# A change to a kernel

A Trainium2 kernel in raw Bass. Each change is traced through the code before it is run; then its result is given, and at the end why.

## The inputs

From the reference program:

~~~python
D_MODEL = 1024
BATCH = 1
SEQ = 512
DEPTH = 1
HEAD_DIM = 64
DIL_CONFIGS = ((128, 1), (512, 4), (2048, 16))
N_DIL_GROUPS = 3
DIL_HEADS = 4
DIL_WIDTH = DIL_HEADS * HEAD_DIM
MOBA_HEADS = 8
MOBA_WIDTH = MOBA_HEADS * HEAD_DIM
MOBA_BLOCK = 256
MOBA_TOPK = 3
MOBA_QCHUNK = 16
RMS_EPS = 1e-6
NEG_INF = -1e30
SPLIT_SIZES = (N_DIL_GROUPS * 3 * DIL_WIDTH, DIL_WIDTH, 3 * MOBA_WIDTH, MOBA_WIDTH, D_MODEL, D_MODEL)
IN_COLS = N_DIL_GROUPS * 3 * DIL_WIDTH + DIL_WIDTH + 4 * MOBA_WIDTH + 2 * D_MODEL
kernel_name = 'hybrid_dilated_moba_gated'
_drawn_inputs = setup_inputs
def setup_inputs(seed: int = 0) -> dict:
    key = jax.random.key(seed)
    ks = jax.random.split(key, 8)
    x = jax.random.normal(ks[0], (BATCH, SEQ, D_MODEL), jnp.float32)
    norm_g = 1.0 + 0.05 * jax.random.normal(ks[1], (DEPTH, D_MODEL), jnp.float32)
    w_in = jax.random.normal(ks[2], (DEPTH, D_MODEL, IN_COLS), jnp.float32) * D_MODEL ** -0.5
    b_merge = 0.1 * jax.random.normal(ks[3], (DEPTH, 2 * D_MODEL), jnp.float32)
    w_pa = jax.random.normal(ks[4], (DEPTH, DIL_WIDTH, D_MODEL), jnp.float32) * DIL_WIDTH ** -0.5
    w_pb = jax.random.normal(ks[5], (DEPTH, MOBA_WIDTH, D_MODEL), jnp.float32) * MOBA_WIDTH ** -0.5
    w_out = jax.random.normal(ks[6], (DEPTH, D_MODEL, D_MODEL), jnp.float32) * D_MODEL ** -0.5
    final_g = 1.0 + 0.05 * jax.random.normal(ks[7], (D_MODEL,), jnp.float32)
    return {'x': x, 'norm_g': norm_g, 'w_in': w_in, 'b_merge': b_merge,
            'w_pa': w_pa, 'w_pb': w_pb, 'w_out': w_out, 'final_g': final_g}
def setup_inputs(seed=0):
    import zlib
    import numpy as np
    out = dict(_drawn_inputs(seed))
    spreads = {}
    factors = {'norm_g': 3.942, 'b_merge': 8.0}
    for name, (base, spread) in spreads.items():
        noise = np.random.default_rng([zlib.crc32(name.encode()), seed]).standard_normal(out[name].shape)
        drawn = base * np.exp(spread * noise) if base else spread * noise
        out[name] = jnp.asarray(drawn.astype(out[name].dtype))
    for name, factor in factors.items():
        out[name] = (out[name] * factor).astype(out[name].dtype)
    return out
~~~

## The kernel

This version passes the check below. Parts that the changes do not touch are left out, as marked.

~~~python
from contextlib import ExitStack
import concourse.bass as bass
from concourse import mybir
import numpy as np
F32 = mybir.dt.float32
F32R = mybir.dt.float32r
I32 = mybir.dt.int32
ALU = mybir.AluOpType
ACT = mybir.ActivationFunctionType
AX = mybir.AxisListType
P = 128
SEQ = 512
D = 1024
TT = SEQ // P
KT_D = D // P
HD = 64
HU = 4
UW = HU * HD
EPS = 1e-6
BIG = 1e32
BAND, QUAD, HEX, FULL = range(4)
UNITS = [BAND, QUAD, HEX, FULL, FULL]
NU = len(UNITS)
NH = NU * HU
NDIL = 3
DIL = [1, 4, 16]
C_A = NDIL * 3 * UW
C_ZA = C_A
C_B = C_ZA + UW
C_ZB = C_B + 3 * 2 * UW
C_RA = C_ZB + 2 * UW
C_RB = C_RA + D
def slopes(n):
    return [float(np.float32(2.0 ** (-8.0 * (i + 1) / n))) for i in range(n)]
SLOPE = slopes(NDIL * HU) + slopes(2 * HU)
CHUNKS = []
# ... lines 37 to 43 left out
ND = D // P
for j in range(ND // 2):
    CHUNKS += [("ra", C_RA + 256 * j), ("rb", C_RB + 256 * j), ("y", 256 * j)]
NS = 2 * len(CHUNKS)
OUT_AT = len(CHUNKS) - 3
LOADS = [("w", c) for c in range(OUT_AT)] + [("out", 0), ("out", 1)] + \
        [("w", c) for c in range(OUT_AT, len(CHUNKS))] + [("out", 2), ("out", 3)]
NRAW = 3
WARM = 14
NRING = 4
LOAD_OF = {item: n for n, item in enumerate(LOADS)}
def step_kind(n):
    return CHUNKS[n // 2][0]
def pbank(n):
    return n % 2
def puse(n):
    return sum(1 for m in range(n) if m % 2 == n % 2 and step_kind(m) != "y")
def ysteps(n):
    return sum(1 for m in range(n) if step_kind(m) == "y")
def fills(kind):
    if kind == FULL:
        return [(0, P * (i + 1), [(i, 0, 0, P * (i + 1))]) for i in range(TT)]
    if kind == BAND:
        return [(P, 512, [(0, P, 0, P), (1, 256, 0, 256)]),
                (0, 512, [(2, 0, P, 256), (3, 256, 2 * P, 256)])]
    return [(0, 512, [(i, P * i, P * i, P) for i in range(TT)])]
def prow(kind):
    if kind == FULL:
        return [(P * i * (i + 1) // 2, P * (i + 1)) for i in range(TT)]
    if kind == BAND:
        return [(P, P), (256, 256), (512, 256), (768, 256)]
    return [(P * i, P) for i in range(TT)]
def pfill(kind, f):
    if kind == FULL:
        return P * f * (f + 1) // 2
    return 512 * f
def blocks(kind):
    out = []
    for i, (at, n) in enumerate(prow(kind)):
        for b in range(n // P):
            kt = b if kind == FULL else (i - n // P + 1 + b if kind == BAND else i)
            out.append((i, kt, at + P * b))
    return out
def minima(kind):
    if kind == FULL:
        return [(i, 1, i) for i in range(TT)]
    if kind == BAND:
        return [(0, 1, 0), (1, 1, 0), (2, 2, 1)]
    return [(0, TT, 0)]
class Head:
    pass
HEADS = []
# ... lines 96 to 105 left out
def scores_slot(h):
    return 6 * (h // HU + 1) + h % HU
SCORES = {scores_slot(h): h for h in range(NH)}
TURNS = {scores_slot(h) + 1: h for h in range(NH)}
VALUES = {scores_slot(h) + 2: h for h in range(NH)}
MISC = []
COEF = scores_slot(NDIL * HU - 1) + 3
# ... lines 113 to 115 left out
GATED_A = {NZ0 + 2: 0, NZ0 + 3: 1}
GATED_B = {NZ0 + 3 + c: c for c in range(4)}
GATED = [("a", 0), ("a", 1), ("b", 0), ("b", 1), ("b", 2), ("b", 3)]
assert COEF + 7 < NZ0 + 2
def gated_in(slot):
    return [n for n, (w, c) in enumerate(GATED)
            if (GATED_A if w == "a" else GATED_B).get(slot) == c]
def hybrid_layer_program(nc, x, norm_g, w_in, b_merge, w_pa, w_pb, w_out, final_g, out):
    stats_dram = nc.dram_tensor("stats_by_position", (SEQ, NDIL * 8), F32, kind="Internal").ap()
    top = ExitStack()
    with top:
        def sb(name, shape, dt, stack=top):
            return stack.enter_context(nc.sbuf_tensor(name, shape, dt))
        def sem(name):
            return top.enter_context(nc.semaphore(name))
        raw = sb("raw", [P, NRAW, 2048], F32)
        w_hi = sb("w_hi", [P, NRING, 1024], F32R)
        w_lo = sb("w_lo", [P, NRING, 1024], F32R)
        gat_hi = sb("gat_hi", [P, 6, SEQ], F32R)
        gat_lo = sb("gat_lo", [P, 6, SEQ], F32R)
        fg = sb("fg", [P, D], F32)
        d_full = sb("d_full", [P, 512], F32)
        d_band = sb("d_band", [P, 512], F32)
        d_quad = sb("d_quad", [P, P], F32)
        d_hex = sb("d_hex", [P, P], F32)
        ident = sb("ident", [P, P], F32)
        vecs = sb("vecs", [24, P], F32)
        gb = sb("gb", [P, 24], F32)
        hbias = sb("hbias", [P, 16], F32)
        ss = sb("ss", [P, 16], F32)
        unread = sb("unread", [P, 1], F32)
        var = sb("var", [P, 8], F32)
        rvar = sb("rvar", [P, 8], F32)
        rstd = sb("rstd", [P, 8], F32)
        hstack = ExitStack()
        hT_hi = sb("hT_hi", [P, KT_D, SEQ], F32R, hstack)
        hT_lo = sb("hT_lo", [P, KT_D, SEQ], F32R, hstack)
        xstack = ExitStack()
        xs = sb("xs", [P, TT, D], F32, xstack)
        squares = sb("squares", [P, TT, D], F32, xstack)
        xstack.close()
        astack = ExitStack()
        probs = sb("probs", [P, 2, 1280], F32, astack)
        KTs = sb("KTs", [P, 2, 2, SEQ], F32, astack)
        QTs = sb("QTs", [P, 2, 2, SEQ], F32, astack)
        Vs = sb("Vs", [P, 2, TT, UW], F32, astack)
        probsT = sb("probsT", [P, 2, 1280], F32, astack)
        o_dil = sb("o_dil", [P, NDIL, TT, UW], F32, astack)
        o_full = sb("o_full", [P, TT, 2 * UW], F32, astack)
        zf = sb("zf", [P, 6, SEQ], F32, astack)
        dil_T = sb("dil_T", [P, 2, SEQ], F32, astack)
        stats = sb("stats", [P, TT, NDIL * 8], F32, astack)
        stats3 = sb("stats3", [P, NDIL * TT, NDIL, 8], F32, astack)
# ... lines 169 to 181 left out
        wo_b_lo = sb("wo_b_lo", [P, 3, D], F32R)
        res = sb("res", [P, 2, D], F32)
        gate = sb("gate", [P, 4, SEQ], F32)
        wo_a_hi = sb("wo_a_hi", [P, 5, D], F32R)
        wo_a_lo = sb("wo_a_lo", [P, 5, D], F32R)
        mrg_hi = sb("mrg_hi", [P, ND, SEQ], F32R)
        mrg_lo = sb("mrg_lo", [P, ND, SEQ], F32R)
        ysum = sb("ysum", [P, 2, SEQ], F32)
        ps = top.enter_context(nc.psum_tensor("ps", [P, 8, 512], F32))
        def ybank(n):
            return SB if ysteps(n) % 2 == 0 else TB
        SB, TB, PVB, MB = 2, 4, 6, 7
        OUT_BANKS = [6, 7, 0, 1, 2, 3, 4, 5]
# ... lines 195 to 203 left out
        dve_chain = sem("dve_chain")
        var_ready = sem("var_ready")
        rstd_ready = sem("rstd_ready")
        x_scaled = sem("x_scaled")
        vecs_turned = sem("vecs_turned")
        gb_ready = sem("gb_ready")
        x_turned = sem("x_turned")
        hT_hi_ready = sem("hT_hi_ready")
        hT_lo_ready = sem("hT_lo_ready")
        hi_ready = sem("hi_ready")
        lo_ready = sem("lo_ready")
# ... lines 215 to 227 left out
        valued = sem("valued")
        values_taken = sem("values_taken")
        stats_out = sem("stats_out")
        stats_in = sem("stats_in")
        gdif_ready = sem("gdif_ready")
        gexp_ready = sem("gexp_ready")
        o_scaled = sem("o_scaled")
        dil_gated = sem("dil_gated")
        gated_hi = sem("gated_hi")
        gated_lo = sem("gated_lo")
        y_taken = sem("y_taken")
        merged = sem("merged")
        mrg_hi_ready = sem("mrg_hi_ready")
        mrg_lo_ready = sem("mrg_lo_ready")
        out_ready = sem("out_ready")
        res_in = [sem(f"res_in{i}") for i in range(2)]
        res_added = sem("res_added")
        res_squared = sem("res_squared")
        out_var = sem("out_var")
        out_rstd = sem("out_rstd")
        out_done = sem("out_done")
        stored = [sem(f"stored{i}") for i in range(2)]
        w_in_t = w_in.rearrange("(k p) c -> p k c", p=P)
        w_pa_t = w_pa.rearrange("(k p) c -> p k c", p=P)
        w_pb_t = w_pb.rearrange("(k p) c -> p k c", p=P)
        w_out_t = w_out.rearrange("(k p) c -> p k c", p=P)
        x_t = x.rearrange("b (n p) d -> p (b n) d", p=P)
        out_t = out.rearrange("b (n p) d -> p (b n) d", p=P)
        def raw_waits(item, half=0):
            if item == ("w", 0):
                return first_half_in[half], 16
            n = LOAD_OF[item]
            count = 0
            for m in range(n % NRAW, n + 1, NRAW):
                k, c = LOADS[m]
                count += 0 if m == 0 else 32 if k == "w" and CHUNKS[c][0] == "y" else 16
            return raw_in[n % NRAW], count
        def halves_before(n):
            return (2 * sum(1 for k, _ in LOADS[:n + 1] if k == "w"),
                    2 * sum(1 for k, _ in LOADS[:n + 1] if k == "out"))
        def raw_half(n):
            slot = LOAD_OF[("w", n // 2)] % NRAW
            kt = 6 if step_kind(n) == "y" else KT_D
            return raw[:, slot, 0:kt * 256].rearrange("p (k c) -> p k c", k=kt)[:, :, P * (n % 2):P * (n % 2) + P], kt
        def ring(t, n, kt):
            return t[:, n % NRING, 0:kt * P].rearrange("p (k c) -> p k c", k=kt)
        def raw_out(k):
            return raw[:, LOAD_OF[("out", k // 2)] % NRAW, D * (k % 2):D * (k % 2) + D]
        def wo(part, k):
            a, b = (wo_a_hi, wo_b_hi) if part == "hi" else (wo_a_lo, wo_b_lo)
            return a[:, k, :] if k < 5 else b[:, k - 5, :]
        def pair_ring(t, n):
            at = n // 2 * 2 % NRING
            return t[:, at:at + 2, :]
        def rows_of(kind, t, i):
            if kind in (QUAD, HEX):
                return t.rearrange("p (i r) -> p r i", r=TT)[:, i, :]
            return t[:, P * i:P * i + P]
        def residue_order(kind, t):
            return t if kind in (BAND, FULL) else t.rearrange("p (i r) -> p r i", r=TT)
        def residue_major(kind, t):
            return t if kind in (BAND, FULL) else t.rearrange("p (r i) -> p r i", r=TT)
        def nmin(h, i, n=1):
            if h.unit < NDIL:
                return stats[:, i:i + n, 8 * h.unit + h.local]
            return fmin[:, h.n - NDIL * HU, i:i + n]
        def psum_den(h, i):
            if h.unit < NDIL:
                return stats[:, i, 8 * h.unit + HU + h.local:8 * h.unit + HU + h.local + 1]
            return fsum[:, h.n - NDIL * HU, i:i + 1]
        def turn_taken_wait(eng, fill):
            eng.wait_ge(turn_taken[fill % 2], fill // 2 + 1)
        def proj_taken_wait(eng, n):
            eng.wait_ge(proj_taken[pbank(n)], puse(n) + 1)
        block = top.enter_context(nc.Block())
        @block.sync
        def _(sp):
            for i in range(TT):
                sp.dma_start(xs[:, i, :], x_t[:, i, :]).then_inc(x_in[i], 16)
            for n, (k, c) in enumerate(LOADS):
                if n >= NRAW:
                    ring_n, out_n = halves_before(n - NRAW)
                    sp.wait_ge(hi_ready, ring_n)
                    sp.wait_ge(lo_ready, ring_n)
                    if out_n:
                        sp.wait_ge(wo_hi_ready, out_n)
                        sp.wait_ge(wo_lo_ready, out_n)
                slot, s = raw[:, n % NRAW, :], raw_in[n % NRAW]
                if k == "out":
                    sp.dma_start(slot.rearrange("p (k c) -> p k c", k=2), w_out_t[:, 2 * c:2 * c + 2, :]).then_inc(s, 16)
                elif CHUNKS[c][0] == "y":
                    at = CHUNKS[c][1]
                    dst = slot[:, 0:6 * 256].rearrange("p (k c) -> p k c", k=6)
                    sp.dma_start(dst[:, 0:2, :], w_pa_t[:, :, at:at + 256]).then_inc(s, 16)
                    sp.dma_start(dst[:, 2:6, :], w_pb_t[:, :, at:at + 256]).then_inc(s, 16)
                else:
                    at = CHUNKS[c][1]
                    dst = slot.rearrange("p (k c) -> p k c", k=KT_D)
                    if n == 0:
                        sp.dma_start(dst[:, :, 0:P], w_in_t[:, :, at:at + P]).then_inc(first_half_in[0], 16)
                        sp.dma_start(dst[:, :, P:256], w_in_t[:, :, at + P:at + 256]).then_inc(first_half_in[1], 16)
                    else:
                        sp.dma_start(dst, w_in_t[:, :, at:at + 256]).then_inc(s, 16)
                if n == 3:
                    sp.dma_start(fg[:, :], final_g.partition_broadcast(P)).then_inc(fg_in, 16)
            sp.wait_ge(projected, NS - 2)
            for i in range(2):
                sp.dma_start(res[:, i, :], x_t[:, i, :]).then_inc(res_in[i], 16)
            for i in range(TT):
                sp.wait_ge(out_done, i + 1)
                sp.dma_start(out_t[:, i, :], res[:, i % 2, :]).then_inc(stored[i % 2], 16)
                if i + 2 < TT:
                    sp.wait_ge(stored[i % 2], 16)
                    sp.dma_start(res[:, i % 2, :], x_t[:, i + 2, :]).then_inc(res_in[i % 2], 16)
            for i in range(2):
                sp.wait_ge(stored[i], 32)
        @block.gpsimd
        def _(pool):
            steps = [0]
            def link(ins):
                ins.then_inc(const_step, 1)
                steps[0] += 1
                pool.wait_ge(const_step, steps[0])
            link(nc.gpsimd.memset(ident[:], 0.0))
            nc.gpsimd.affine_select(out=ident[:], in_=ident[:], compare_op=ALU.not_equal, fill=1.0, base=0,
                                    pattern=[[-1, P]], channel_multiplier=1).then_inc(consts_ready, 1)
            pool.wait_ge(consts_ready, 1)
            def lows(n):
                pool.wait_ge(hi_ready, n + 1)
                s, count = raw_waits(("w", n // 2), n % 2)
                pool.wait_ge(s, count)
                if n >= NRING:
                    pool.wait_ge(projected, n - 2)
                src, kt = raw_half(n)
                nc.gpsimd.tensor_tensor(ring(w_lo, n, kt), src, ring(w_hi, n, kt).bitcast(F32),
                                        ALU.subtract).then_inc(lo_ready, 1)
            link(nc.gpsimd.iota(d_full[:], [[-1, 512]], base=384, channel_multiplier=1,
                                allow_small_or_imprecise_dtypes=True))
            link(nc.gpsimd.affine_select(out=d_full[:], in_=d_full[:], compare_op=ALU.is_ge, fill=BIG, base=384,
                                         pattern=[[-1, 512]], channel_multiplier=1))
            band = d_band[:].rearrange("p (a c) -> p a c", a=2)
            link(nc.gpsimd.iota(band, [[0, 2], [-1, 256]], base=P, channel_multiplier=1,
                                allow_small_or_imprecise_dtypes=True))
            link(nc.gpsimd.affine_select(out=band, in_=band, compare_op=ALU.is_ge, fill=BIG, base=P,
                                         pattern=[[0, 2], [-1, 256]], channel_multiplier=1))
            link(nc.gpsimd.affine_select(out=band, in_=band, compare_op=ALU.is_ge, fill=BIG, base=0,
                                         pattern=[[0, 2], [1, 256]], channel_multiplier=-1))
            link(nc.gpsimd.iota(d_quad[:], [[-4, P]], base=0, channel_multiplier=4,
                                allow_small_or_imprecise_dtypes=True))
            link(nc.gpsimd.affine_select(out=d_quad[:], in_=d_quad[:], compare_op=ALU.is_ge, fill=BIG, base=0,
                                         pattern=[[-1, P]], channel_multiplier=1))
            nc.gpsimd.iota(d_hex[:].bitcast(I32), [[-1, P]], base=0, channel_multiplier=1).then_inc(consts_ready, 1)
            pool.wait_ge(consts_ready, 2)
            pool.wait_ge(hi_ready, 1)
            pool.wait_ge(first_half_in[1], 16)
            src, kt = raw_half(1)
            nc.gpsimd.tensor_copy(ring(w_hi, 1, kt), src).then_inc(hi_ready, 1)
            pool.wait_ge(lo_ready, 1)
            for n in range(1, NS):
                lows(n)
        @block.tensor
        def _(pe):
            pe.wait_ge(consts_ready, 1)
            for _ in range(WARM):
                pe.matmul(ps[:, 0, 0:P], ident[:, :], ident[:, :], start=True, stop=True)
            for i in range(TT):
                pe.wait_ge(x_scaled, i + 1)
                for k in range(KT_D):
                    last = pe.transpose(ps[:, k, P * i:P * i + P], xs[:, i, P * k:P * k + P], ident[:, :])
                last.then_inc(x_turned, 1)
                if i == 1:
                    pe.wait_ge(vec_in, 32)
                    pe.transpose(ps[:, 7, SEQ - 24:SEQ], vecs[:, :], ident[0:24, 0:24]).then_inc(vecs_turned, 1)
                if i == 2:
                    pe.wait_ge(gb_ready, 1)
            def weights_wait(n):
                pe.wait_ge(hi_ready, n + 1)
                pe.wait_ge(lo_ready, n + 1)
            def term(out, k, kts, wh, wl, hh, hl):
                pe.matmul(out, wh, hh, start=(k == 0), stop=False)
                pe.matmul(out, wh, hl, start=False, stop=False)
                return pe.matmul(out, wl, hh, start=False, stop=(k == kts - 1))
            def step_pieces(n):
                kind = step_kind(n)
                def start():
                    weights_wait(n)
                    if kind == "v":
                        weights_wait(n // 2 * 2 + 1)
                    if kind == "y":
                        if ysteps(n) == 0:
                            pe.wait_ge(gated_hi, 6)
                            pe.wait_ge(gated_lo, 6)
                            pe.wait_ge(masked, _s)
                            turn_taken_wait(pe, _t - 1)
                            turn_taken_wait(pe, _t - 2)
                        if ysteps(n) >= 2:
                            pe.wait_ge(y_taken, ysteps(n) - 1)
                    elif puse(n):
                        pe.wait_ge(proj_taken[pbank(n)], puse(n))
                def column_tile(k):
                    if n < 2:
                        pe.wait_ge(hT_lo_ready, max(k, n) + 1)
                    last = term(ps[:, pbank(n), :], k, KT_D, ring(w_hi, n, KT_D)[:, k, :],
                                ring(w_lo, n, KT_D)[:, k, :], hT_hi[:, k, :], hT_lo[:, k, :])
                    if k == KT_D - 1:
                        last.then_inc(projected, 1)
                def value_rows(i, ks):
                    kind_u = UNITS[n // 6]
                    t = 2 * (n % 2) + i
                    for k in ks:
                        hh, hl = (rows_of(kind_u, h[:, k, :], t) for h in (hT_hi, hT_lo))
                        wh, wl = (pair_ring(w, n)[:, :, P * k:P * k + P] for w in (w_hi, w_lo))
                        o = ps[:, pbank(n), UW * i:UW * i + UW].rearrange("p (j c) -> p j c", j=2)
                        pe.matmul(o, hh, wh, start=(k == 0), stop=False)
                        pe.matmul(o, hl, wh, start=False, stop=False)
                        last = pe.matmul(o, hh, wl, start=False, stop=(k == KT_D - 1))
                    if i == 1 and ks[-1] == KT_D - 1:
                        last.then_inc(projected, 1)
                def branches(ks):
                    for k in ks:
                        b = k >= 2
                        last = term(ps[:, ybank(n) + b, :], k - 2 * b, 4 if b else 2, ring(w_hi, n, 6)[:, k, :],
                                    ring(w_lo, n, 6)[:, k, :], gat_hi[:, k, :], gat_lo[:, k, :])
                    if ks[-1] == 5:
                        last.then_inc(projected, 1)
                if kind == "v":
                    pieces = [lambda i=i, k=k: value_rows(i, [k, k + 1]) for i in range(2) for k in range(0, KT_D, 2)]
                elif kind == "y":
                    pieces = [lambda k=k: branches([k, k + 1]) for k in range(0, 6, 2)]
                else:
                    pieces = [lambda k=k: column_tile(k) for k in range(KT_D)]
                first = pieces[0]
                pieces[0] = lambda: (start(), first())
                return pieces
            def turn_misc(m, what, at):
                if m:
                    pe.wait_ge(misc_taken, m)
                if what == "a":
                    c, g = at
                    pe.wait_ge(o_scaled, g + 1)
                    src = [o_dil[:, g, t, P * c:P * c + P] for t in range(TT)]
                else:
                    pe.wait_ge(values_taken, NDIL * HU + 2 * at + 2)
                    src = [o_full[:, t, P * at:P * at + P] for t in range(TT)]
                for t in range(TT):
                    last = pe.transpose(ps[:, MB, P * t:P * t + P], src[t], ident[:, :])
                last.then_inc(misc_ready, 1)
            def scores(h, f):
# ... lines 476 to 479 left out
                K, Q = (t[h.part:h.part + HD, u % 2, h.pair, :] for t in (KTs, QTs))
                for f, (_, _, tiles) in [(f, h.fills[f])]:
                    if h.s0 + f >= 2:
                        pe.wait_ge(masked, h.s0 + f - 1)
                    for i, at, k0, nk in tiles:
                        last = pe.matmul(ps[:, SB + (h.s0 + f) % 2, at:at + nk], Q[:, P * i:P * i + P],
                                         K[:, k0:k0 + nk], start=True, stop=True)
                    last.then_inc(scored, 1)
            def turns(h, f):
                for f in [f]:
                    if h.t0 + f >= 2:
                        turn_taken_wait(pe, h.t0 + f - 2)
                    for b, (i, _, at) in enumerate(h.blocks[4 * f:4 * f + 4]):
                        pe.wait_ge(exp_ready, TT * h.n + i + 1)
                        last = pe.transpose(ps[:, TB + (h.t0 + f) % 2, P * b:P * b + P],
                                            probs[:, h.n % 2, at:at + P], ident[:, :])
                    last.then_inc(turned, 1)
# ... lines 497 to 555 left out
        def _(act):
            def highs(n):
                s, count = raw_waits(("w", n // 2), n % 2)
                act.wait_ge(s, count)
                if n == 2:
                    act.wait_ge(hi_ready, 2)
                if n >= NRING:
                    act.wait_ge(projected, n - 2)
                src, kt = raw_half(n)
                nc.scalar.copy(ring(w_hi, n, kt), src).then_inc(hi_ready, 1)
            def wo_highs(k):
                s, count = raw_waits(("out", k // 2))
                act.wait_ge(s, count)
                if k == 0:
                    act.wait_ge(gated_lo, 6)
                    act.wait_ge(gated_hi, 6)
                if k == 5:
                    act.wait_ge(projected, NS - 2)
                nc.scalar.copy(wo("hi", k), raw_out(k)).then_inc(wo_hi_ready, 1)
# ... lines 575 to 578 left out
            for i in range(TT):
                act.wait_ge(x_in[i], 16)
                nc.scalar.activation(squares[:, i, :], xs[:, i, :], ACT.Square,
                                     accum_out=ss[:, i:i + 1]).then_inc(squared, 1)
                act.wait_ge(var_ready, i + 1)
                nc.scalar.activation(rstd[:, i:i + 1], rvar[:, i:i + 1], ACT.Sqrt).then_inc(rstd_ready, 1)
            highs(0)
            act.wait_ge(x_turned, TT)
            act.wait_ge(gb_ready, 1)
            for k in range(KT_D):
                nc.scalar.activation(hT_hi[:, k, :], ps[:, k, :], ACT.Copy,
                                     scale=gb[:, k:k + 1]).then_inc(hT_hi_ready, 1)
            def take_step(n):
                kind = step_kind(n)
                u, j = n // 6, n % 2
                src = ps[:, pbank(n), :]
                if kind in ("q", "v"):
                    act.wait_ge(projected, n + 1)
                    if kind == "q":
# ... lines 598 to 600 left out
                        nc.scalar.activation(residue_major(UNITS[u], dst), residue_order(UNITS[u], src), ACT.Copy,
                                             scale=HD ** -0.5).then_inc(proj_taken[pbank(n)], 1)
                    else:
                        if u >= 2:
# ... lines 605 to 607 left out
                elif kind == "z":
                    act.wait_ge(projected, n + 1)
                    nc.scalar.activation(zf[:, n - NZ0, :], src, ACT.Tanh, scale=0.5).then_inc(z_tanh, 1)
                elif kind in ("ra", "rb"):
                    act.wait_ge(projected, n + 1)
# ... lines 613 to 618 left out
                    nc.scalar.activation(gate[:, 2 * b + j, :], src, ACT.Tanh, scale=0.5,
                                         bias=hbias[:, 8 * b + c:8 * b + c + 1]).then_inc(proj_taken[pbank(n)], 1)
            def take_turns(h):
                for f in range(h.tfills):
                    if (h.t0 + f) % 2 == 0:
                        act.wait_ge(turned, h.t0 + f + 1)
                        if h.n >= 2:
                            act.wait_ge(valued, h.n - 1)
                        n = P * len(h.blocks[4 * f:4 * f + 4])
                        nc.scalar.copy(probsT[:, h.n % 2, 512 * f:512 * f + n],
                                       ps[:, TB, 0:n]).then_inc(turn_taken[0], 1)
            def exps(h):
                for i, (at, n) in enumerate(h.rows):
                    k = [a <= i < a + c for a, c, _ in h.minima].index(True)
                    act.wait_ge(min_ready, h.m0 + k + 1)
                    row = probs[:, h.n % 2, at:at + n]
                    nc.scalar.activation(row, row, ACT.Exp, bias=nmin(h, i), scale=-1.0,
                                         accum_out=psum_den(h, i)).then_inc(exp_ready, 1)
            def by_position(g):
                if DIL[g] == 1:
                    return [(stats_dram.rearrange("(n p) c -> p n c", p=P), slice(0, P))]
                return [(stats_dram.rearrange("(p n) c -> p n c", p=P), slice(0, P))]
            n_out = [0]
            def store_stats(g):
                act.wait_ge(exp_ready, TT * HU * (g + 1))
                for view, part in by_position(g):
                    act.dma_start(view[:, :, 8 * g:8 * g + 8], stats[part, :, 8 * g:8 * g + 8]).then_inc(stats_out, 16)
                    n_out[0] += 1
            def load_stats():
                act.wait_ge(stats_out, 16 * n_out[0])
                for g in range(NDIL):
                    for view, part in by_position(g):
                        dst = stats3[part, TT * g:TT * g + TT, :, :].rearrange("p n g c -> p n (g c)")
                        act.dma_start(dst, view).then_inc(stats_in, 16)
            def merged_high(n):
                d = ysteps(n)
                act.wait_ge(merged, d + 1)
                nc.scalar.copy(mrg_hi[:, d, :], ysum[:, d % 2, :]).then_inc(mrg_hi_ready, 1)
            for s in range(NS):
                if s:
                    take_step(s - 1)
                if s + 2 < NS:
                    highs(s + 2)
                if s and step_kind(s - 1) == "y":
                    merged_high(s - 1)
                if s == 2 * OUT_AT - 3:
                    for k in range(4):
                        wo_highs(k)
                if s >= NS - 2:
                    for k in (4, 5) if s == NS - 2 else (6, 7):
                        wo_highs(k)
                if s - 1 >= 0:
                    for n in gated_in(s - 1):
                        w, c = GATED[n]
                        if w == "a":
                            act.wait_ge(dil_gated, c + 1)
                        else:
                            act.wait_ge(misc_taken, [m[1:] for m in MISC].index(("b", c)) + 1)
                        t = c if w == "a" else 2 + c
                        nc.scalar.copy(gat_hi[:, t, :], zf[:, t, :]).then_inc(gated_hi, 1)
                if s in TURNS:
                    take_turns(HEADS[TURNS[s]])
                for g in range(NDIL):
                    if s == scores_slot(HU * g + 3) + 1:
                        store_stats(g)
                if s == COEF - 1:
                    load_stats()
                if s == COEF:
                    act.wait_ge(gdif_ready, 1)
                    nc.scalar.activation(gexp[:], gdif[:], ACT.Exp).then_inc(gexp_ready, 1)
                if s in SCORES:
                    exps(HEADS[SCORES[s]])
            merged_high(NS - 1)
            for i in range(TT):
                for e in range(2):
                    act.wait_ge(res_added, 2 * i + e + 1)
                    nc.scalar.activation(ps[:, OUT_BANKS[2 * i + e], :], res[:, i % 2, 512 * e:512 * e + 512],
                                         ACT.Square, accum_out=ss[:, 4 + 2 * i + e:5 + 2 * i + e]).then_inc(res_squared, 1)
                act.wait_ge(out_var, i + 1)
                nc.scalar.activation(rstd[:, 4 + i:5 + i], rvar[:, 4 + i:5 + i], ACT.Sqrt).then_inc(out_rstd, 1)
        @block.vector
        def _(dve):
            chain = [0]
            def link(ins):
                ins.then_inc(dve_chain, 1)
                chain[0] += 1
                dve.wait_ge(dve_chain, chain[0])
            def scale_rows(i):
                dve.wait_ge(rstd_ready, i + 1)
                nc.vector.tensor_scalar(xs[:, i, :], xs[:, i, :], rstd[:, i:i + 1], None,
                                        ALU.mult).then_inc(x_scaled, 1)
            for i in range(TT):
                dve.wait_ge(squared, i + 1)
                link(nc.vector.tensor_scalar(var[:, i:i + 1], ss[:, i:i + 1], 1.0 / D, EPS, ALU.mult, ALU.add))
                nc.vector.reciprocal(rvar[:, i:i + 1], var[:, i:i + 1]).then_inc(var_ready, 1)
                if i == 2:
                    dve.wait_ge(vecs_turned, 1)
                    link(nc.vector.tensor_copy(gb[:], ps[:, 7, SEQ - 24:SEQ]))
                    nc.vector.tensor_scalar(hbias[:], gb[:, 8:24], 0.5, None, ALU.mult).then_inc(gb_ready, 1)
                scale_rows(i)
            dve.wait_ge(hi_ready, 1)
            src, kt = raw_half(0)
            nc.vector.tensor_tensor(ring(w_lo, 0, kt), src, ring(w_hi, 0, kt).bitcast(F32),
                                    ALU.subtract).then_inc(lo_ready, 1)
            for k in range(KT_D):
                dve.wait_ge(hT_hi_ready, k + 1)
                nc.vector.scalar_tensor_tensor(out=hT_lo[:, k, :], in0=ps[:, k, :], scalar=gb[:, k:k + 1],
                                               in1=hT_hi[:, k, :].bitcast(F32), op0=ALU.mult,
                                               op1=ALU.subtract).then_inc(hT_lo_ready, 1)
            def wo_lows(k):
                dve.wait_ge(wo_hi_ready, k + 1)
                nc.vector.tensor_tensor(wo("lo", k), raw_out(k), wo("hi", k).bitcast(F32),
                                        ALU.subtract).then_inc(wo_lo_ready, 1)
            def take_step(n):
                kind, u, j = step_kind(n), n // 6, n % 2
                if kind == "k":
                    dve.wait_ge(projected, n + 1)
                    if u >= 2:
                        dve.wait_ge(scored, HEADS[HU * (u - 1)].s0)
                    nc.vector.tensor_copy(residue_major(UNITS[u], KTs[:, u % 2, j, :]),
                                          residue_order(UNITS[u], ps[:, pbank(n), :])).then_inc(proj_taken[pbank(n)], 1)
                elif kind == "z":
                    z = zf[:, n - NZ0, :]
                    dve.wait_ge(z_tanh, n - NZ0 + 1)
                    nc.vector.scalar_tensor_tensor(out=z, in0=z, scalar=1.0, in1=ps[:, pbank(n), :],
                                                   op0=ALU.add, op1=ALU.mult).then_inc(proj_taken[pbank(n)], 1)
            def take_misc(m, what, at):
                dve.wait_ge(misc_ready, m + 1)
                src = ps[:, MB, :]
                if what == "a":
                    c, g = at
                    acc = dil_T[:, c, :]
                    if g == 0:
                        nc.vector.tensor_copy(acc, src).then_inc(misc_taken, 1)
                    else:
                        dve.wait_ge(misc_taken, m)
                        acc = residue_order(g, acc)
                        nc.vector.tensor_tensor(acc, residue_major(g, src), acc, ALU.add).then_inc(misc_taken, 1)
                else:
                    z = zf[:, 2 + at, :]
                    proj_taken_wait(dve, NZ0 + 2 + at)
                    nc.vector.tensor_tensor(z, src, z, ALU.mult).then_inc(misc_taken, 1)
            def gate_dilated(c):
                n = GATED.index(("a", c))
                m = [w == "a" and at == (c, NDIL - 1) for _, w, at in MISC].index(True)
                dve.wait_ge(misc_taken, m + 1)
                proj_taken_wait(dve, NZ0 + c)
                nc.vector.tensor_tensor(zf[:, c, :], dil_T[:, c, :], zf[:, c, :], ALU.mult).then_inc(dil_gated, 1)
            def gated_lows(n):
                w, c = GATED[n]
                t = c if w == "a" else 2 + c
                dve.wait_ge(gated_hi, n + 1)
                nc.vector.tensor_tensor(gat_lo[:, t, :], zf[:, t, :], gat_hi[:, t, :].bitcast(F32),
                                        ALU.subtract).then_inc(gated_lo, 1)
            def take_turns(h):
                for f in range(h.tfills):
                    if (h.t0 + f) % 2 == 1:
                        dve.wait_ge(turned, h.t0 + f + 1)
                        if h.n >= 2:
                            dve.wait_ge(valued, h.n - 1)
                        n = P * len(h.blocks[4 * f:4 * f + 4])
                        nc.vector.tensor_copy(probsT[:, h.n % 2, 512 * f:512 * f + n],
                                              ps[:, TB + 1, 0:n]).then_inc(turn_taken[1], 1)
            def mask_fill(h, f):
                lo, hi, _ = h.fills[f]
# ... lines 784 to 799 left out
            def min_rows(h, k):
                i, n, f = h.minima[k]
                dve.wait_ge(masked, h.s0 + f + 1)
                at, w = h.rows[i]
                src = probs[:, h.n % 2, at:at + n * w].rearrange("p (i c) -> p i c", i=n)
                nc.vector.tensor_reduce(nmin(h, i, n), src, AX.X, ALU.min).then_inc(min_ready, 1)
            def softmax_in(h):
                k = 0
                for f in range(len(h.fills)):
                    mask_fill(h, f)
                    while k < len(h.minima) and h.minima[k][2] < f:
                        min_rows(h, k)
                        k += 1
                while k < len(h.minima):
                    min_rows(h, k)
                    k += 1
            def take_values(h):
# ... lines 817 to 821 left out
                else:
# ... lines 823 to 825 left out
                    nc.vector.tensor_tensor(o_full[:, :, HD * n:HD * n + HD], src,
                                            frec[:, n, :].unsqueeze(2).broadcast_to([P, TT, HD]),
                                            ALU.mult).then_inc(values_taken, 1)
            def coef_begin():
                dve.wait_ge(stats_in, 16 * NDIL)
                m = [stats3[:, :, g, 0:HU] for g in range(NDIL)]
                link(nc.vector.tensor_tensor(gmin[:], m[0], m[1], ALU.min))
                link(nc.vector.tensor_tensor(gmin[:], gmin[:], m[2], ALU.min))
                nc.vector.tensor_tensor(gdif[:], gmin[:].unsqueeze(2).broadcast_to([P, NDIL * TT, NDIL, HU]),
                                        stats3[:, :, :, 0:HU], ALU.subtract).then_inc(gdif_ready, 1)
            def coef_end():
                dve.wait_ge(gexp_ready, 1)
                link(nc.vector.tensor_tensor(gsum[:], gexp[:], stats3[:, :, :, HU:2 * HU], ALU.mult))
                link(nc.vector.tensor_tensor(gtot[:], gsum[:, :, 0, :], gsum[:, :, 1, :], ALU.add))
                link(nc.vector.tensor_tensor(gtot[:], gtot[:], gsum[:, :, 2, :], ALU.add))
                link(nc.vector.reciprocal(grec[:], gtot[:]))
                for g in range(NDIL):
                    r = slice(TT * g, TT * g + TT)
                    last = nc.vector.tensor_tensor(coef[:, r, :], gexp[:, r, g, :], grec[:, r, :], ALU.mult)
                    link(last)
            def scale_group(g):
                dve.wait_ge(values_taken, HU * (g + 1))
                o = o_dil[:, g, :, :].rearrange("p t (h c) -> p (t h) c", c=HD)
                c = coef[:, TT * g:TT * g + TT, :].rearrange("p t h -> p (t h)")
                nc.vector.tensor_tensor(o, o, c.unsqueeze(2).broadcast_to([P, TT * HU, HD]),
                                        ALU.mult).then_inc(o_scaled, 1)
            def merge(n):
                d, j = ysteps(n), n % 2
# ... lines 854 to 861 left out
                g = gate[:, 2 + j, :]
                nc.vector.scalar_tensor_tensor(out=g, in0=g, scalar=1.0, in1=ps[:, ybank(n) + 1, :], op0=ALU.add,
                                               op1=ALU.mult).then_inc(y_taken, 1)
                dve.wait_ge(y_taken, d + 1)
                acc = ysum[:, d % 2, :]
                nc.vector.tensor_tensor(acc, acc, g, ALU.add).then_inc(merged, 1)
                dve.wait_ge(mrg_hi_ready, d + 1)
                nc.vector.tensor_tensor(mrg_lo[:, d, :], acc, mrg_hi[:, d, :].bitcast(F32),
                                        ALU.subtract).then_inc(mrg_lo_ready, 1)
            dve.wait_ge(consts_ready, 2)
            apart = d_hex[:].bitcast(I32)
            link(nc.vector.tensor_scalar(apart, apart, 3, None, ALU.bitwise_and))
            link(nc.vector.tensor_scalar(d_hex[:], apart, 1.0, BIG, ALU.min, ALU.mult))
            link(nc.vector.tensor_tensor(d_hex[:], d_hex[:], d_quad[:], ALU.max))
            for s in range(NS):
                if s:
                    take_step(s - 1)
                if s and step_kind(s - 1) == "y":
                    merge(s - 1)
                if s == 2 * OUT_AT - 3:
                    for k in range(4):
                        wo_lows(k)
                if s >= NS - 2:
                    for k in (4, 5) if s == NS - 2 else (6, 7):
                        wo_lows(k)
                if s == COEF + 1:
# ... lines 888 to 897 left out
                if s in TURNS:
                    take_turns(HEADS[TURNS[s]])
                if s in SCORES:
                    softmax_in(HEADS[SCORES[s]])
                if s in GATED_A:
                    gate_dilated(GATED_A[s])
                for n in gated_in(s - 1):
                    gated_lows(n)
            merge(NS - 1)
            dve.wait_ge(fg_in, 16)
            for i in range(TT):
                dve.wait_ge(res_in[i % 2], 16 * (i // 2 + 1))
                r = res[:, i % 2, :]
                for e in range(2):
                    half = r[:, 512 * e:512 * e + 512]
                    dve.wait_ge(out_ready, 2 * i + e + 1)
                    nc.vector.scalar_tensor_tensor(out=half, in0=ps[:, OUT_BANKS[2 * i + e], :], scalar=0.25,
                                                   in1=half, op0=ALU.mult, op1=ALU.add).then_inc(res_added, 1)
                dve.wait_ge(res_squared, 2 * i + 2)
                a = 4 + 2 * i
                link(nc.vector.tensor_tensor(var[:, 4 + i:5 + i], ss[:, a:a + 1], ss[:, a + 1:a + 2], ALU.add))
                link(nc.vector.tensor_scalar(var[:, 4 + i:5 + i], var[:, 4 + i:5 + i], 1.0 / D, EPS,
                                             ALU.mult, ALU.add))
                nc.vector.reciprocal(rvar[:, 4 + i:5 + i], var[:, 4 + i:5 + i]).then_inc(out_var, 1)
                dve.wait_ge(out_rstd, i + 1)
                nc.vector.scalar_tensor_tensor(out=r, in0=r, scalar=rstd[:, 4 + i:5 + i], in1=fg[:], op0=ALU.mult,
                                               op1=ALU.mult).then_inc(out_done, 1)
_INS = ["x", "norm_g", "w_in", "b_merge", "w_pa", "w_pb", "w_out", "final_g"]
_FLAT = {"w_in", "w_pa", "w_pb", "w_out"}
def kernel(**inputs):
    import concourse.bacc as bacc
    from concourse.bass_utils import run_bass_kernel_spmd
    nc = bacc.Bacc("TRN2", target_bir_lowering=False, num_devices=1)
    arrays, args = {}, []
    for name in _INS:
        a = np.ascontiguousarray(inputs[name])
        if name in _FLAT:
            a = a.reshape(a.shape[1:])
        arrays[f"in_{name}"] = a
        args.append(nc.dram_tensor(f"in_{name}", a.shape, mybir.dt.from_np(a.dtype), kind="ExternalInput").ap())
    out = nc.dram_tensor("out_0", (1, SEQ, D), F32, kind="ExternalOutput").ap()
    hybrid_layer_program(nc, *args, out)
    r = run_bass_kernel_spmd(nc, [arrays], core_ids=[0])
    return r.results[0]["out_0"]
~~~

## The check

Each version is built for the chip and then run in the instruction-level simulator with its race detector on. The run must end, and the outputs must be finite and agree with the reference within bounds. A version can fail by a data race, a semaphore race, a deadlock, NaN or inf, wrong values, a read of memory that it has not written, or a refusal by the build. The simulator fills memory that was never written with NaN and refuses most reads of bytes that still belong to an earlier tile.

## Change 1, to the kernel above

~~~diff
--- before.py
+++ after.py
@@ -144,8 +144,10 @@
         hbias = sb("hbias", [P, 16], F32)
         ss = sb("ss", [P, 16], F32)
         unread = sb("unread", [P, 1], F32)
-        var = sb("var", [P, 8], F32)
-        rvar = sb("rvar", [P, 8], F32)
+        var = sb("var", [P, TT], F32)
+        rvar = sb("rvar", [P, TT], F32)
+        mean0 = sb("mean0", [P, TT], F32)
+        rms = sb("rms", [P, TT], F32)
         rstd = sb("rstd", [P, 8], F32)
         hstack = ExitStack()
         hT_hi = sb("hT_hi", [P, KT_D, SEQ], F32R, hstack)
@@ -243,9 +245,9 @@
         res_in = [sem(f"res_in{i}") for i in range(2)]
         res_added = sem("res_added")
         res_squared = sem("res_squared")
-        out_var = sem("out_var")
-        out_rstd = sem("out_rstd")
+        out_rms = sem("out_rms")
         out_done = sem("out_done")
+        out_mean0 = sem("out_mean0")
         stored = [sem(f"stored{i}") for i in range(2)]
         w_in_t = w_in.rearrange("(k p) c -> p k c", p=P)
         w_pa_t = w_pa.rearrange("(k p) c -> p k c", p=P)
@@ -334,13 +336,15 @@
             for i in range(2):
                 sp.dma_start(res[:, i, :], x_t[:, i, :]).then_inc(res_in[i], 16)
             for i in range(TT):
-                sp.wait_ge(out_done, i + 1)
-                sp.dma_start(out_t[:, i, :], res[:, i % 2, :]).then_inc(stored[i % 2], 16)
+                for e in range(2):
+                    half = slice(512 * e, 512 * e + 512)
+                    sp.wait_ge(out_done, 2 * i + e + 1)
+                    sp.dma_start(out_t[:, i, half], res[:, i % 2, half]).then_inc(stored[i % 2], 16)
                 if i + 2 < TT:
-                    sp.wait_ge(stored[i % 2], 16)
+                    sp.wait_ge(stored[i % 2], 32)
                     sp.dma_start(res[:, i % 2, :], x_t[:, i + 2, :]).then_inc(res_in[i % 2], 16)
             for i in range(2):
-                sp.wait_ge(stored[i], 32)
+                sp.wait_ge(stored[i], 64)
         @block.gpsimd
         def _(pool):
             steps = [0]
@@ -393,20 +397,24 @@
             for i in range(TT):
                 pe.wait_ge(x_scaled, i + 1)
                 for k in range(KT_D):
+                    if i == TT - 1 and k == 7:
+                        pe.wait_ge(gb_ready, 1)
                     last = pe.transpose(ps[:, k, P * i:P * i + P], xs[:, i, P * k:P * k + P], ident[:, :])
                 last.then_inc(x_turned, 1)
-                if i == 1:
+                if i == TT - 2:
                     pe.wait_ge(vec_in, 32)
                     pe.transpose(ps[:, 7, SEQ - 24:SEQ], vecs[:, :], ident[0:24, 0:24]).then_inc(vecs_turned, 1)
-                if i == 2:
-                    pe.wait_ge(gb_ready, 1)
             def weights_wait(n):
                 pe.wait_ge(hi_ready, n + 1)
                 pe.wait_ge(lo_ready, n + 1)
-            def term(out, k, kts, wh, wl, hh, hl):
+            def term(out, k, kts, wh, wl, hh, hl, hh_count=0):
+                if hh_count:
+                    pe.wait_ge(hT_hi_ready, hh_count)
                 pe.matmul(out, wh, hh, start=(k == 0), stop=False)
-                pe.matmul(out, wh, hl, start=False, stop=False)
-                return pe.matmul(out, wl, hh, start=False, stop=(k == kts - 1))
+                pe.matmul(out, wl, hh, start=False, stop=False)
+                if hh_count:
+                    pe.wait_ge(hT_lo_ready, hh_count)
+                return pe.matmul(out, wh, hl, start=False, stop=(k == kts - 1))
             def step_pieces(n):
                 kind = step_kind(n)
                 def start():
@@ -425,10 +433,13 @@
                     elif puse(n):
                         pe.wait_ge(proj_taken[pbank(n)], puse(n))
                 def column_tile(k):
-                    if n < 2:
-                        pe.wait_ge(hT_lo_ready, max(k, n) + 1)
+                    if n == 1 and k == 0:
+                        pe.wait_ge(hT_lo_ready, 2)
+                    if n == 0 and k == 0:
+                        pe.wait_ge(hT_lo_ready, 1)
                     last = term(ps[:, pbank(n), :], k, KT_D, ring(w_hi, n, KT_D)[:, k, :],
-                                ring(w_lo, n, KT_D)[:, k, :], hT_hi[:, k, :], hT_lo[:, k, :])
+                                ring(w_lo, n, KT_D)[:, k, :], hT_hi[:, k, :], hT_lo[:, k, :],
+                                hh_count=k + 1 if n == 0 else 0)
                     if k == KT_D - 1:
                         last.then_inc(projected, 1)
                 def value_rows(i, ks):
@@ -694,8 +705,10 @@
                     act.wait_ge(res_added, 2 * i + e + 1)
                     nc.scalar.activation(ps[:, OUT_BANKS[2 * i + e], :], res[:, i % 2, 512 * e:512 * e + 512],
                                          ACT.Square, accum_out=ss[:, 4 + 2 * i + e:5 + 2 * i + e]).then_inc(res_squared, 1)
-                act.wait_ge(out_var, i + 1)
-                nc.scalar.activation(rstd[:, 4 + i:5 + i], rvar[:, 4 + i:5 + i], ACT.Sqrt).then_inc(out_rstd, 1)
+                act.wait_ge(out_mean0, i + 1)
+                act.wait_ge(res_squared, 2 * i + 2)
+                nc.scalar.activation(rms[:, i:i + 1], ss[:, 5 + 2 * i:6 + 2 * i], ACT.Sqrt, scale=1.0 / D,
+                                     bias=mean0[:, i:i + 1]).then_inc(out_rms, 1)
         @block.vector
         def _(dve):
             chain = [0]
@@ -711,11 +724,10 @@
                 dve.wait_ge(squared, i + 1)
                 link(nc.vector.tensor_scalar(var[:, i:i + 1], ss[:, i:i + 1], 1.0 / D, EPS, ALU.mult, ALU.add))
                 nc.vector.reciprocal(rvar[:, i:i + 1], var[:, i:i + 1]).then_inc(var_ready, 1)
-                if i == 2:
-                    dve.wait_ge(vecs_turned, 1)
-                    link(nc.vector.tensor_copy(gb[:], ps[:, 7, SEQ - 24:SEQ]))
-                    nc.vector.tensor_scalar(hbias[:], gb[:, 8:24], 0.5, None, ALU.mult).then_inc(gb_ready, 1)
                 scale_rows(i)
+            dve.wait_ge(vecs_turned, 1)
+            link(nc.vector.tensor_copy(gb[:], ps[:, 7, SEQ - 24:SEQ]))
+            nc.vector.tensor_scalar(hbias[:], gb[:, 8:24], 0.5, None, ALU.mult).then_inc(gb_ready, 1)
             dve.wait_ge(hi_ready, 1)
             src, kt = raw_half(0)
             nc.vector.tensor_tensor(ring(w_lo, 0, kt), src, ring(w_hi, 0, kt).bitcast(F32),
@@ -913,15 +925,17 @@
                     dve.wait_ge(out_ready, 2 * i + e + 1)
                     nc.vector.scalar_tensor_tensor(out=half, in0=ps[:, OUT_BANKS[2 * i + e], :], scalar=0.25,
                                                    in1=half, op0=ALU.mult, op1=ALU.add).then_inc(res_added, 1)
-                dve.wait_ge(res_squared, 2 * i + 2)
-                a = 4 + 2 * i
-                link(nc.vector.tensor_tensor(var[:, 4 + i:5 + i], ss[:, a:a + 1], ss[:, a + 1:a + 2], ALU.add))
-                link(nc.vector.tensor_scalar(var[:, 4 + i:5 + i], var[:, 4 + i:5 + i], 1.0 / D, EPS,
-                                             ALU.mult, ALU.add))
-                nc.vector.reciprocal(rvar[:, 4 + i:5 + i], var[:, 4 + i:5 + i]).then_inc(out_var, 1)
-                dve.wait_ge(out_rstd, i + 1)
-                nc.vector.scalar_tensor_tensor(out=r, in0=r, scalar=rstd[:, 4 + i:5 + i], in1=fg[:], op0=ALU.mult,
-                                               op1=ALU.mult).then_inc(out_done, 1)
+                    if e == 0:
+                        dve.wait_ge(res_squared, 2 * i + 1)
+                        nc.vector.tensor_scalar(mean0[:, i:i + 1], ss[:, 4 + 2 * i:5 + 2 * i], 1.0 / D, EPS,
+                                                ALU.mult, ALU.add).then_inc(out_mean0, 1)
+                dve.wait_ge(out_rms, i + 1)
+                link(nc.vector.reciprocal(rstd[:, 4 + i:5 + i], rms[:, i:i + 1]))
+                for e in range(2):
+                    half = r[:, 512 * e:512 * e + 512]
+                    nc.vector.scalar_tensor_tensor(out=half, in0=half, scalar=rstd[:, 4 + i:5 + i],
+                                                   in1=fg[:, 512 * e:512 * e + 512], op0=ALU.mult,
+                                                   op1=ALU.mult).then_inc(out_done, 1)
 _INS = ["x", "norm_g", "w_in", "b_merge", "w_pa", "w_pb", "w_out", "final_g"]
 _FLAT = {"w_in", "w_pa", "w_pb", "w_out"}
 def kernel(**inputs):
~~~

### Trace

1. Hunks in order.
- `var`, `rvar` shrink from 8 to 4 columns; new `mean0`, `rms`, both [P,4].
- Semaphores `out_var`, `out_rstd` go; `out_rms`, `out_mean0` come.
- SP tail: each output row tile is stored as two halves; `stored` thresholds become 32 and 64, `out_done` counts to 8.
- PE prologue: the `vecs` transpose moves from after i=1 to after i=2; the `gb_ready` wait moves before i=3, k=7 (bank 7).
- `term`: matmul order becomes wh·hh, wl·hh, wh·hl, with optional waits `hh_count`.
- `column_tile`: waits changed for n=0 and n=1.
- ACT tail: Sqrt now reads `ss` with bias `mean0` and writes `rms`.
- DVE prologue: the `gb`/`hbias` block moves after the loop.
- DVE tail: `mean0` after e=0, reciprocal into `rstd`, scaling in two halves.

2. Columns and space. Every printed use of `var` and `rvar` now has index i in 0..3, since the tail uses at 4+i were deleted. `rstd` keeps 8 columns and is written at 4+i. Bytes per partition: 32+32 before, four times 16 after, so growth is zero, or a few tens of bytes under padding. The stacked buffers declared later keep the same relative overlay.

3. Does the moved `vecs` transpose collide in bank 7? It writes columns 488:512, inside the slot 384:512 that i=3, k=7 fills. PE order: i=2 k=0..7, `vecs` transpose with `vecs_turned` to 1, then i=3 k=0..6 into banks 0..6, then `pe.wait_ge(gb_ready, 1)`, then bank 7. DVE reads bank 7 between `vecs_turned` >= 1 and the linked copy, and `gb_ready` fires on the later `hbias` operation. Matmuls complete in program order on PE by the Trainium skill's page on PSUM, so i=2's bank 7 write is done when `vecs_turned` rises. The collision is closed by the k == 7 wait.

4. Can that arrangement deadlock? PE at i=3 needs `x_scaled` 4. DVE issues `scale_rows(3)` before its `vecs_turned` wait, and `scale_rows(3)` needs only `rstd_ready` 4 from ACT, whose loop needs `var_ready` and `x_in`. PE reaches the `vecs` transpose with `x_scaled` 3. ACT's `highs(0)` comes before its waits for `x_turned` and `gb_ready`, so DVE's next `hi_ready` 1 wait is met too. The source of `vec_in` is in left-out lines, and that wait was merely moved later. No cycle.

5. Who reads `gb` and `hbias` first? ACT's hT_hi loop waits `act.wait_ge(gb_ready, 1)`; DVE's hT_lo loop first waits `hT_hi_ready`, itself behind `gb_ready`. `hbias` is read by ACT in `take_step`, later in the same stream.

6. Step n=0 of `term`. k=0: `hT_lo_ready` >= 1 precedes the first write to bank 0. DVE read bank 0 to reach that count, after ACT's read through `hT_hi_ready` 1, so both readers of bank 0 are finished. k=3: wait `hT_hi_ready` 4, two matmuls with hh slice 3, wait `hT_lo_ready` 4, matmul with hl slice 3. k=7: counts 8 and 8. Meanwhile ACT and DVE read banks above 0, while PE writes bank 0 only.

7. Step n=1 writes bank 1. `if n == 1 and k == 0` waits `hT_lo_ready` 2, the release of bank 1 by both engines. Its later k slices carry no wait: is hT_lo slice 7 written? PE's own wait for 8 in step 0 comes earlier in its queue if steps run in number order; the driving loop is left out, but `projected` is counted as n+1 throughout, which requires that order. Closed on that numbering.

8. Do `start`, `stop` and return value survive the reorder? First matmul has start at k=0, last has stop at kts-1 and is returned, so `projected` still fires after both ring operands are read. The call in `branches` keeps working positionally through the default `hh_count=0`.

9. Tail, i=0. DVE adds e=0 (`res_added` 1). ACT squares into bank 6 and `ss[4]` (`res_squared` 1). DVE waits 1, writes `mean0[0]` = ss4/D+EPS (`out_mean0` 1), then adds e=1 from bank 7 (`res_added` 2). ACT squares into `ss[5]` (`res_squared` 2), waits `out_mean0` 1 and `res_squared` 2, computes rms = sqrt(ss5/D + mean0). Sum is (ss4+ss5)/D+EPS, correct. DVE waits `out_rms` 1, reciprocal, linked, then scales. i=3 uses `ss[10]`, `ss[11]`, counts 7 and 8, `out_rms` 4; 16 columns suffice.

10. Does ACT's own read of `ss[5+2i]` race its accumulator? `act.wait_ge(res_squared, 2 * i + 2)` stands between, and only ACT increments it. Does DVE block before feeding ACT? Its `res_squared` 2i+1 wait needs only `res_added` 2i+1, already issued. No deadlock.

11. In-place halves: the scaling reads `res` written by the adds; `out_rms` i+1 descends from `res_added` 2i+2 and from ACT's reads of both halves. The fresh `rstd` scalar is the dangerous same-engine read named by the Trainium skill's page on VectorE perf modes, and `link(nc.vector.reciprocal(...))` supplies the wait.

12. Stores. `out_done` is 1, 2 for i=0, then 7, 8 for i=3. `stored[0]` receives 16+16 before the wait for 32: two DMAs share it, and the Trainium skill's DMA page warns that partial counts mislead, yet 32 is the total of everything issued, so both landed. Only then is `res[:,0]` reloaded, taking `res_in[0]` to 32 for DVE at i=2. Final 64 equals four stores per slot.

13. Operands: Sqrt with an immediate scale and a [P,1] SBUF bias fits ACTIVATE; reciprocal on VectorE is legal. The riskiest new access is DVE's bank 7 read beside PE's i=3 transposes, closed by the `gb_ready` wait at k == 7. No fault remains, so the forecast is a pass.

Verdict before the run: it passes the check (chance of passing: 92 in 100).

### Result

The version passed the check.

## Why change 1 passed

A near version failed with a data race:

~~~text
PsumBankConflict: PSUM bank conflict (core 0): PE WRITE(ps) and the earlier DVE READ(ps) both use PSUM bank 7, partitions 0-31, and nothing orders them: the earlier instruction is DVE instruction #10 and engine PE is only synchronized with DVE instructions through #9.
Prior Instruction I-4012 : DVE TensorCopy wait:S[vecs_turned]>=1 out=[dt.float32@gb_set:[[24, 128], [1, 24]]] in=[dt.float32@ps_set+4072:[[4096, 128], [1, 24]]]  update:S[dve_chain]++1
[cut]
~~~

From that version to this one (the hunks that bear on the fault; 5 others are left out):

~~~diff
--- before.py
+++ after.py
@@ -394,11 +398,11 @@
                 pe.wait_ge(x_scaled, i + 1)
                 for k in range(KT_D):
+                    if i == TT - 1 and k == 7:
+                        pe.wait_ge(gb_ready, 1)
                     last = pe.transpose(ps[:, k, P * i:P * i + P], xs[:, i, P * k:P * k + P], ident[:, :])
                 last.then_inc(x_turned, 1)
-                if i == 1:
+                if i == TT - 2:
                     pe.wait_ge(vec_in, 32)
                     pe.transpose(ps[:, 7, SEQ - 24:SEQ], vecs[:, :], ident[0:24, 0:24]).then_inc(vecs_turned, 1)
-                if i == 2:
-                    pe.wait_ge(gb_ready, 1)
             def weights_wait(n):
                 pe.wait_ge(hi_ready, n + 1)
@@ -720,8 +726,7 @@
                 nc.vector.reciprocal(rvar[:, i:i + 1], var[:, i:i + 1]).then_inc(var_ready, 1)
                 scale_rows(i)
-                if i == 2:
-                    dve.wait_ge(vecs_turned, 1)
-                    link(nc.vector.tensor_copy(gb[:], ps[:, 7, SEQ - 24:SEQ]))
-                    nc.vector.tensor_scalar(hbias[:], gb[:, 8:24], 0.5, None, ALU.mult).then_inc(gb_ready, 1)
+            dve.wait_ge(vecs_turned, 1)
+            link(nc.vector.tensor_copy(gb[:], ps[:, 7, SEQ - 24:SEQ]))
+            nc.vector.tensor_scalar(hbias[:], gb[:, 8:24], 0.5, None, ALU.mult).then_inc(gb_ready, 1)
             dve.wait_ge(hi_ready, 1)
             src, kt = raw_half(0)
~~~

The rule comes from the message and from the Trainium skill's page on PSUM: two engines on one bank and quadrant need an ordering, whichever columns they touch. DVE's `tensor_copy(gb[:], ps[:, 7, SEQ - 24:SEQ])` reads bank 7, and PE's k=7 transposes write it.

In this version the `vecs` transpose follows the i=2 transposes. PE's next bank 7 write is i=3, k=7, directly behind `pe.wait_ge(gb_ready, 1)`. That count comes from the `hbias` operation, issued after the linked copy has completed.

In the near version PE turned `vecs` after i=1 and waited for `gb_ready` only after all the i=2 transposes. DVE did `scale_rows(2)` before the copy. Three DVE instructions a trip make `scale_rows(2)` #9 and the copy #10. The wait for `x_scaled` 3 therefore synchronizes PE through #9 only, as the message says. The PE write is likely the i=2, k=7 transpose; its line is cut.

In the kernel before the change, the copy stood ahead of `scale_rows(i)` at i == 2, so `x_scaled` 3 implied that the copy was done. The change removes that cover, and the k == 7 wait replaces it.

The trace in hindsight. The forecast was right. Step 3 decided it: it followed PE's order through bank 7 and closed the read with the wait at i=3, k=7; the near version failed on that same DVE read, against a PE write one trip earlier, at i=2. Step 13 named the same access as the riskiest.

The counts recompute: `res_squared` 7 and 8 for i=3, `res_in[0]` 32 at i=2, and 64 as four stores of 16 per slot.

Step 4 left the source of `vec_in` to unprinted lines, and step 7 took the step order from the `projected` counts because the driving loop is left out. The simulator pass settles both for the simulator's run; behaviour on a chip was not run.

To carry over. When a PSUM read by one engine is moved past an instruction whose semaphore the writing engine waits on, check which wait now orders the next write to that bank, even if the columns differ.
